# Splitting the PE transposes of the query blocks and of the second residual pass into two 64-row transposes

A Trainium2 kernel in raw Bass, reviewed for correctness before it was run.

## The reference

~~~python
import math
import jax, jax.numpy as jnp
from jax import lax
import numpy as np
D_MODEL = 2048
BATCH = 1
SEQ = 256
DEPTH = 1
CHUNK = 64
EPS = 1e-6
MIX_WIDTH = D_MODEL
RET_HEAD_DIM = 128
RET_WIDTH = MIX_WIDTH // 2
RET_HEADS = RET_WIDTH // RET_HEAD_DIM
ROPE_BASE = 10000.0
SWA_HEAD_DIM = 64
SWA_WIDTH = MIX_WIDTH - RET_WIDTH
SWA_HEADS = SWA_WIDTH // SWA_HEAD_DIM
SWA_GQA_RATIO = 8
SWA_KV_HEADS = SWA_HEADS // SWA_GQA_RATIO
SWA_WINDOW = 128
WINDOW_CHUNKS = SWA_WINDOW // CHUNK
RET_COLS = 4 * RET_WIDTH
SWA_Q_COLS = SWA_HEADS * SWA_HEAD_DIM
SWA_KV_COLS = SWA_KV_HEADS * SWA_HEAD_DIM
SWA_COLS = SWA_Q_COLS + 2 * SWA_KV_COLS
IN_COLS = RET_COLS + SWA_COLS
D_FF = ((8 * D_MODEL // 3 + 255) // 256) * 256
CONV_WIDTH = 3
NEG_INF = -1e30
kernel_name = "hybrid_retention_swa_sink_convglu"
def rms_norm(x, g):
    xf = x.astype(jnp.float32)
    y = xf * lax.rsqrt(jnp.mean(xf * xf, axis=-1, keepdims=True) + EPS)
    return (y * g.astype(jnp.float32)).astype(x.dtype)
def rotary(x, pos):
    d = x.shape[-1]
    half = d // 2
    inv_freq = ROPE_BASE ** (-jnp.arange(half, dtype=jnp.float32) / half)
    ang = pos[:, None] * inv_freq[None, :]
    cos = jnp.cos(ang)[None, :, None, :]
    sin = jnp.sin(ang)[None, :, None, :]
    xf = x.astype(jnp.float32)
    x1, x2 = xf[..., :half], xf[..., half:]
    return jnp.concatenate([x1 * cos - x2 * sin, x1 * sin + x2 * cos], axis=-1).astype(x.dtype)
def retention(q, k, v, g, gn_gain):
    B, T, H, d = q.shape
    NC = T // CHUNK
    log_gamma = jnp.log1p(-jnp.exp2(-5.0 - jnp.arange(H, dtype=jnp.float32)))
    idx = jnp.arange(CHUNK, dtype=jnp.float32)
    decay_intra = jnp.exp(log_gamma[:, None, None] * jnp.abs(idx[:, None] - idx[None, :]))
    decay_q = jnp.exp((idx[:, None] + 1.0) * log_gamma[None, :])
    decay_k = jnp.exp((CHUNK - 1.0 - idx)[:, None] * log_gamma[None, :])
    decay_chunk = jnp.exp(CHUNK * log_gamma)
    qc = q.reshape(B, NC, CHUNK, H, d)
    kc = k.reshape(B, NC, CHUNK, H, d)
    vc = v.reshape(B, NC, CHUNK, H, d)
    s = jnp.einsum('bnqhd,bnkhd->bnhqk', qc, kc) * decay_intra[None, None]
    o_intra = jnp.einsum('bnhqk,bnkhe->bnqhe', s, vc)
    def step(S, inp):
        qi, ki, vi = inp
        o = jnp.einsum('bqhd,bhde->bqhe', qi, S) * decay_q[None, :, :, None]
        S = S * decay_chunk[None, :, None, None] + jnp.einsum(
            'bkhd,bkhe->bhde', ki * decay_k[None, :, :, None], vi)
        return S, o
    S0 = jnp.zeros((B, H, d, d), jnp.float32)
    xs = (jnp.moveaxis(qc, 1, 0), jnp.moveaxis(kc, 1, 0), jnp.moveaxis(vc, 1, 0))
    _, o_inter = lax.scan(step, S0, xs)
    o = (o_intra + jnp.moveaxis(o_inter, 0, 1)).astype(jnp.float32).reshape(B, T, H, d)
    mu = jnp.mean(o, axis=-1, keepdims=True)
    var = jnp.mean(jnp.square(o - mu), axis=-1, keepdims=True)
    on = ((o - mu) * lax.rsqrt(var + EPS)).reshape(B, T, H * d) * gn_gain.astype(jnp.float32)
    return (jax.nn.silu(g.astype(jnp.float32)) * on).astype(q.dtype)
def swa_sink_attention(q, k, v, sinks):
    B, T, Hq, d = q.shape
    Hkv = k.shape[2]
    G = Hq // Hkv
    NC = T // CHUNK
    W = WINDOW_CHUNKS
    qc = q.reshape(B, NC, CHUNK, Hkv, G, d)
    kc = k.reshape(B, NC, CHUNK, Hkv, d)
    vc = v.reshape(B, NC, CHUNK, Hkv, d)
    pad = ((0, 0), (W - 1, 0), (0, 0), (0, 0), (0, 0))
    kp = jnp.pad(kc, pad)
    vp = jnp.pad(vc, pad)
    kb = jnp.concatenate([kp[:, j:j + NC] for j in range(W)], axis=2)
    vb = jnp.concatenate([vp[:, j:j + NC] for j in range(W)], axis=2)
    key_chunk = jnp.arange(NC)[:, None] - (W - 1) + (jnp.arange(W * CHUNK) // CHUNK)[None, :]
    valid = key_chunk >= 0
    s = jnp.einsum('bnqhgd,bnkhd->bhgnqk', qc, kb).astype(jnp.float32) * (d ** -0.5)
    s = jnp.where(valid[None, None, None, :, None, :], s, NEG_INF)
    sink = sinks.astype(jnp.float32).reshape(Hkv, G)[None, :, :, None, None, None]
    m = jnp.maximum(jnp.max(s, axis=-1, keepdims=True), sink)
    p = jnp.exp(s - m)
    denom = jnp.sum(p, axis=-1, keepdims=True) + jnp.exp(sink - m)
    pn = (p / denom).astype(v.dtype)
    o = jnp.einsum('bhgnqk,bnkhd->bnqhgd', pn, vb)
    return o.reshape(B, T, Hq * d)
def causal_depthwise_conv(a, w, b):
    F = a.shape[-1]
    y = lax.conv_general_dilated(
        a, w.reshape(CONV_WIDTH, 1, F).astype(a.dtype),
        window_strides=(1,), padding=[(CONV_WIDTH - 1, 0)],
        dimension_numbers=('NWC', 'WIO', 'NWC'), feature_group_count=F)
    return y + b
def setup_inputs(seed: int = 0) -> dict:
    key = jax.random.key(seed)
    ks = jax.random.split(key, 13)
    f32 = jnp.float32
    nrm = lambda k, shape: jax.random.normal(k, shape, f32)
    return {
        "x": nrm(ks[0], (BATCH, SEQ, D_MODEL)),
        "ln1": 1.0 + 0.02 * nrm(ks[1], (DEPTH, D_MODEL)),
        "w_in": nrm(ks[2], (DEPTH, D_MODEL, IN_COLS)) * D_MODEL ** -0.5,
        "b_swa": 0.02 * nrm(ks[3], (DEPTH, SWA_COLS)),
        "ret_gn": 1.0 + 0.02 * nrm(ks[4], (DEPTH, RET_WIDTH)),
        "sinks": nrm(ks[5], (DEPTH, SWA_HEADS)),
        "w_out": nrm(ks[6], (DEPTH, MIX_WIDTH, D_MODEL)) * MIX_WIDTH ** -0.5,
        "ln2": 1.0 + 0.02 * nrm(ks[7], (DEPTH, D_MODEL)),
        "w_ffn_in": nrm(ks[8], (DEPTH, D_MODEL, 2 * D_FF)) * D_MODEL ** -0.5,
        "conv_w": nrm(ks[9], (DEPTH, CONV_WIDTH, D_FF)) * CONV_WIDTH ** -0.5,
        "conv_b": 0.02 * nrm(ks[10], (DEPTH, D_FF)),
        "w_ffn_out": nrm(ks[11], (DEPTH, D_FF, D_MODEL)) * D_FF ** -0.5,
        "ln_f": 1.0 + 0.02 * nrm(ks[12], (D_MODEL,)),
    }
def reference(x, ln1, w_in, b_swa, ret_gn, sinks, w_out, ln2, w_ffn_in, conv_w, conv_b, w_ffn_out, ln_f):
    B, T, _ = x.shape
    pos = jnp.arange(T, dtype=jnp.float32)
    for l in range(DEPTH):
        h = rms_norm(x, ln1[l])
        p = h @ w_in[l]
        rq, rk, rv, rg = jnp.split(p[..., :RET_COLS], 4, axis=-1)
        sp = p[..., RET_COLS:] + b_swa[l]
        sq = sp[..., :SWA_Q_COLS]
        sk = sp[..., SWA_Q_COLS:SWA_Q_COLS + SWA_KV_COLS]
        sv = sp[..., SWA_Q_COLS + SWA_KV_COLS:]
        rq = rotary(rq.reshape(B, T, RET_HEADS, RET_HEAD_DIM), pos) * (RET_HEAD_DIM ** -0.5)
        rk = rotary(rk.reshape(B, T, RET_HEADS, RET_HEAD_DIM), pos)
        rv = rv.reshape(B, T, RET_HEADS, RET_HEAD_DIM)
        r_out = retention(rq, rk, rv, rg, ret_gn[l])
        s_out = swa_sink_attention(
            sq.reshape(B, T, SWA_HEADS, SWA_HEAD_DIM),
            sk.reshape(B, T, SWA_KV_HEADS, SWA_HEAD_DIM),
            sv.reshape(B, T, SWA_KV_HEADS, SWA_HEAD_DIM),
            sinks[l])
        mix = jnp.concatenate([r_out, s_out.astype(r_out.dtype)], axis=-1)
        x = x + mix @ w_out[l]
        h = rms_norm(x, ln2[l])
        u = h @ w_ffn_in[l]
        a, b = jnp.split(u, 2, axis=-1)
        a = causal_depthwise_conv(a, conv_w[l], conv_b[l])
        x = x + (jax.nn.gelu(a, approximate=False) * b) @ w_ffn_out[l]
    return rms_norm(x, ln_f)
_drawn_inputs = setup_inputs
def setup_inputs(seed=0):
    import zlib
    import numpy as np
    out = dict(_drawn_inputs(seed))
    spreads = {}
    factors = {'ln1': 2.961,
     'b_swa': 12.85,
     'ret_gn': 6.66,
     'sinks': 64.0,
     'ln2': 10.507,
     'conv_b': 14.99,
     'ln_f': 8.467}
    for name, (base, spread) in spreads.items():
        noise = np.random.default_rng([zlib.crc32(name.encode()), seed]).standard_normal(out[name].shape)
        drawn = base * np.exp(spread * noise) if base else spread * noise
        out[name] = __import__('jax').numpy.asarray(drawn.astype(out[name].dtype))
    for name, factor in factors.items():
        out[name] = (out[name] * factor).astype(out[name].dtype)
    return out
~~~

## The kernel before

This version passed the check below.

Parts that the change does not touch are left out, as marked.

~~~python
from contextlib import ExitStack
import numpy as np
import concourse.bass as bass
from concourse import mybir
F32 = mybir.dt.float32
F32R = mybir.dt.float32r
BF16 = mybir.dt.bfloat16
I32 = mybir.dt.int32
ALU = mybir.AluOpType
ACT = mybir.ActivationFunctionType
AX_X = mybir.AxisListType.X
P = 128
D_MODEL = 2048
SEQ = 256
TOK = SEQ // P
KT = D_MODEL // P
COLS = 512
EPS = 1e-6
CHUNK = 64
RET_HEADS = 8
RET_DIM = 128
RET_WIDTH = RET_HEADS * RET_DIM
SWA_HEADS = 16
SWA_DIM = 64
SWA_KV = 2
PAIRS = SWA_HEADS // 2
SWA_Q0 = 4 * RET_WIDTH
SWA_KV0 = SWA_Q0 + SWA_HEADS * SWA_DIM
KV_COLS = 2 * SWA_KV * SWA_DIM
WINDOW = 2 * CHUNK
D_FF = 5632
GROUPS = D_FF // COLS
FT = COLS // P
BLOCKS = D_MODEL // COLS
NEG = -1e30
ROOT_MAGIC = float(0x5F3759DF)
ROOT_STEPS = 9
LAST_STEPS = 6
WARM_UP = 8
KEEP_WARM = 10
RAW = 8
SPLIT = 4
KV_TILE = 0
Q_TILE = KV_TILE + 4
HEAD_TILE = Q_TILE + 16
OUT_TILE = HEAD_TILE + 8 * RET_HEADS
FFN_TILE = OUT_TILE + 8 * BLOCKS
GROUP_TILES = 16
DOWN_TILE = FFN_TILE + GROUP_TILES * GROUPS
FFT = D_FF // P
TILES = DOWN_TILE + 2 * FFT
PAIR_RING = 3
DOWN_PAIRS = FFT // 2
LAST_PAIR = 2 * DOWN_PAIRS - 1
S_PAIRS = list(range(3, 18, 2))
S_SLOT = {pair: i for i, pair in enumerate(S_PAIRS)}
S_SUMS = 4
X_ADDS = 6
X_OUT_AT = (20, 43)
GAIN_AT = 18
C_LN1 = 0
C_LN2 = C_LN1 + KT
C_GN = C_LN2 + KT
C_QB = C_GN + RET_HEADS
C_CB = C_QB + PAIRS
C_W01 = C_CB + D_FF // P
C_W2 = C_W01 + 2 * (D_FF // P)
N_COLS = C_W2 + D_FF // P
COL_SETS = [(C_LN1, C_LN2), (C_LN2, C_W01), (C_W01, C_W2), (C_W2, N_COLS)]
OUT_ROWS = [(0, 1), (2, 3), (4, 5), (8, 9), (10, 12), (13, 14), (6, 11), (7, 15)]
OUT_NEEDS = [6, 6, 6, 6, 6, 6, 7, 8]
Y_PARTS0 = [slice(0, 1024), slice(1024, 2048)]
Y_PARTS1 = [slice(0, 1280), slice(1280, 2048)]
LAST_BANKS = [(2, 0), (3, 0), (2, 1), (3, 1)]
OUT_ORDER = ([(0, t) for t in range(7)] + [(1, t) for t in range(7)] + [(0, 7), (1, 7)]
             + [(b, t) for b in (2, 3) for t in range(8)])
TURN_AFTER = {17: 0, 19: 1, 26: 2}
def is_seven(pair):
    return pair % DOWN_PAIRS in S_SLOT
def sevens_before(pair):
    return sum(is_seven(p) for p in range(pair))
def is_head_tile(n):
    return HEAD_TILE <= n < OUT_TILE
def landed_value(n):
    return 16 * sum(2 if is_head_tile(m) else 1 for m in range(n % RAW, n + 1, RAW))
def build(nc, x, ln1, w_in, b_swa, ret_gn, sinks, w_out, ln2, w_ffn_in, conv_w, conv_b, w_ffn_out,
          ln_f, ident_in, rope_in, mask_in, decay_in, y):
# ... lines 88 to 95 left out
    with ExitStack() as ctx:
        def sb(name, shape, dt=F32, scope=ctx):
            return scope.enter_context(nc.sbuf_tensor(name, shape, dt))
        def sem(name):
            return ctx.enter_context(nc.semaphore(name))
        ident = sb("ident", [P, P])
        cols = sb("cols", [P, N_COLS])
        sumsq = sb("sumsq", [P, TOK, BLOCKS])
# ... lines 104 to 107 left out
        to_2048 = sb("to_2048", [P, 72])
        x_res = sb("x_res", [P, TOK, D_MODEL])
        raw = sb("raw", [P, RAW, 2 * COLS])
        w_hi = sb("w_hi", [P, SPLIT, 2 * COLS], F32R)
        w_lo = sb("w_lo", [P, SPLIT, 2 * COLS], F32R)
        part1 = ctx.enter_context(ExitStack())
        def s1(name, shape, dt=F32):
            return sb(name, shape, dt, part1)
        h_both = s1("h_both", [P, KT, 2, SEQ], F32R)
        h_hi, h_lo = h_both[:, :, 0, :], h_both[:, :, 1, :]
# ... lines 118 to 121 left out
        mask = s1("mask", [P, TOK * WINDOW])
        under_decay = s1("under_decay", [P, CHUNK])
        decay = s1("decay", [P, RET_HEADS, 2 * P])
        kv_bias = s1("kv_bias", [P, KV_COLS])
        neg_sink = s1("neg_sink", [P, SWA_HEADS])
        proj = s1("proj", [P, 2, TOK, 4, P])
        rot_a = s1("rot_a", [P, TOK, 2, P])
        rot_b = s1("rot_b", [P, TOK, 2, P])
# ... lines 130 to 155 left out
        r_denom = s1("r_denom", [P, 4])
        x_squares = proj[:].rearrange("p a t g n -> p (a t g n)")
        part1.close()
        w_hi_third = sb("w_hi_third", [P, 2, 2 * COLS], F32R)
# ... lines 160 to 181 left out
        def pair_hi(r):
            return (w_hi[:, 0:2, :], w_hi[:, 2:4, :], w_hi_third[:])[r % PAIR_RING]
        def pair_lo(r):
            return (w_lo[:, 0:2, :], w_lo[:, 2:4, :], w_lo_third[:])[r % PAIR_RING]
        def pair_raw(r):
            n = (DOWN_TILE + 2 * r) % RAW
            return raw[:, n:n + 2, :]
        def part_hi(r):
            return (g_hi[:, 0], g_hi[:, 1], g_hi_third[:])[r % PAIR_RING]
        def part_lo(r):
            return (g_lo[:, 0], g_lo[:, 1], g_lo_third[:])[r % PAIR_RING]
        def g_pair(r):
            kt = 2 * (r % DOWN_PAIRS)
            return g_tok[:, kt:kt + 2, :].rearrange("p k (t n) -> p (k t) n", t=TOK)
        rstd_wide = proj[:, 1].rearrange("p t g n -> p (t g n)")[:, 0:TOK * P].rearrange("p (t n) -> p t n", t=TOK)
        squares = proj[:, 0].rearrange("p t g n -> p (t g n)")[:, 0:COLS].rearrange("p (a n) -> p a n", a=2)
        acc0, acc1, bank_s, bank_tr = (ctx.enter_context(nc.psum_tensor(name, [P, 2, COLS], F32))
                                       for name in ("acc0", "acc1", "bank_s", "bank_tr"))
        acc = [[pair[:, t, :] for t in range(TOK)] for pair in (acc0, acc1)]
        bank_s0, bank_s1, bank_t, bank_r = bank_s[:, 0, :], bank_s[:, 1, :], bank_tr[:, 0, :], bank_tr[:, 1, :]
        turn_banks = [bank_s0, bank_s1, bank_t, bank_r]
        a_banks, b_banks = (acc0, bank_s), (acc1, bank_tr)
        raw_landed = [sem(f"raw_landed{r}") for r in range(RAW)]
# ... lines 205 to 303 left out
        def _(sp):
            def free_raw(n):
                if not isinstance(n, int) or n >= RAW:
                    sp.wait_ge(lo_ready, n - RAW + 1)
            def load(n, slot, source):
                free_raw(n)
                sp.dma_start(raw[:, slot, :].rearrange("p (t n) -> p t n", n=source.shape[-1]),
                             source).then_inc(raw_landed[slot], 16)
            def load_head(n, slot, head, k):
                free_raw(n)
# ... lines 314 to 335 left out
            for c in range(BLOCKS):
                own = slice(c * COLS, (c + 1) * COLS)
                sp.dma_start(x_res[:, :, own], x_v[:, :, own]).then_inc(x_landed[c], 16)
                if c < 2:
                    load_kv(KV_TILE + c)
# ... lines 341 to 353 left out
                        n = HEAD_TILE + 8 * j + k
                        load_head(i * 16 + n, n % RAW, i * 2 + j, k)
            for n in range(OUT_TILE, FFN_TILE):
                load_out(n)
            for k in range(8):
                load_up(FFN_TILE + k, (FFN_TILE + k) % RAW, k, 0)
            for k in range(8):
                load_up(FFN_TILE + 8 + k, (FFN_TILE + 8 + k) % RAW, k, D_FF)
            with sp.Fori(0, GROUPS - 1) as f:
                n = FFN_TILE + GROUP_TILES
                for k in range(8):
                    load_up(f * GROUP_TILES + (n + k), (n + k) % RAW, k, f * COLS + COLS)
                for k in range(8):
                    load_up(f * GROUP_TILES + (n + 8 + k), (n + 8 + k) % RAW, k, f * COLS + (COLS + D_FF))
            for m in range(16):
                load_down_static(m)
            for m in range(16, 2 * FFT):
                load_down_static(m)
                if m == 2 * (DOWN_PAIRS + 14) + 1:
                    sp.wait_ge(g_lo_ready, DOWN_PAIRS + 12)
                    sp.dma_start(lnf_row[:], ln_f.partition_broadcast(P)).then_inc(lnf_landed, 16)
            for t, part, ready, count in ((0, Y_PARTS0[0], y_by_act, 1), (0, Y_PARTS0[1], y_by_act, 2),
                                          (1, Y_PARTS1[0], y_by_dve, 1)):
                sp.wait_ge(ready, count)
                sp.dma_start(y_v[:, t, part], y_tok[:, t, part]).then_inc(y_stored, 16)
            sp.wait_ge(y_stored, 4 * 16)
        @block.tensor
        def _(pe):
            mm, turn = nc.tensor.matmul, nc.tensor.transpose
            def three_pass(out, lhs_hi, lhs_lo, rhs_hi, rhs_lo, first, last):
                mm(out, lhs_hi, rhs_hi, start=first, stop=False, skip_group_check=True)
                mm(out, lhs_hi, rhs_lo, start=False, stop=False, skip_group_check=True)
                return mm(out, lhs_lo, rhs_hi, start=False, stop=last, skip_group_check=True)
            def half_tile(t, slot, banks, act_hi, act_lo, row_blocks, first, last):
                width = 2 * COLS // len(row_blocks)
                for q, kt in enumerate(row_blocks):
                    own, w = slice(t * P, (t + 1) * P), slice(q * width, (q + 1) * width)
                    ins = three_pass(banks[t][:, 0:width], act_hi[:, kt, own], act_lo[:, kt, own],
                                     w_hi[:, slot, w], w_lo[:, slot, w],
                                     first and q == 0, last and q == len(row_blocks) - 1)
                return ins
            def tile(n, slot, banks, act_hi, act_lo, row_blocks, first, last):
                pe.wait_ge(lo_ready, n + 1)
                half_tile(0, slot, banks, act_hi, act_lo, row_blocks, first, last)
                half_tile(1, slot, banks, act_hi, act_lo, row_blocks, first, last).then_inc(tile_used, 1)
            def x_turn(g, before):
                if g >= 4:
                    pe.wait_ge(h_lo_ready, before + g - 3)
                for q in range(2):
                    for t in range(TOK):
                        c = (2 * g + q) * P
                        ins = turn(turn_banks[g % 4][:, (2 * q + t) * P:(2 * q + t + 1) * P],
                                   x_res[:, t, c:c + P], ident[:])
                ins.then_inc(h_turned, 1)
            def cols_turn(i, bank):
                c0, c1 = COL_SETS[i]
                return turn(bank[:, c0:c1], rows[0:c1 - c0, i, :], ident[0:c1 - c0, 0:c1 - c0])
            def q_turn(b):
                pe.wait_ge(q_in_sbuf, TOK * (b + 1))
                if b:
                    pe.wait_ge(q_ready, FT)
                for pair in range(4):
                    for t in range(TOK):
                        out = turn_banks[pair // 2][:, (pair % 2) * SEQ + t * P:(pair % 2) * SEQ + (t + 1) * P]
                        ins = turn(out, proj[:, b, t, pair, :], ident[:])
                    ins.then_inc(q_turned, 1)
            pe.wait_ge(zeros_ready, 1)
            for _ in range(WARM_UP):
                mm(bank_r[:], zeros[:, 0:P], zeros, start=True, stop=True)
            pe.wait_ge(ident_landed, 16)
            pe.wait_ge(ln1_landed, 16)
            cols_turn(0, acc[0][0]).then_inc(cols_turned, 1)
            for m in range(4):
                for g in ((0, 1, 2, 3), (4, 5, 6, 7), (), ())[m]:
                    if g == 2:
                        for _ in range(KEEP_WARM):
                            mm(acc[0][1][:], zeros[:, 0:P], zeros, start=True, stop=True)
                    pe.wait_ge(x_landed[g // 2], 16)
                    x_turn(g, 0)
                pe.wait_ge(h_lo_ready, 2 * m + 2)
                tile(KV_TILE + m, m % SPLIT, acc[1], h_hi, h_lo, range(4 * m, 4 * m + 4), m == 0, m == 3)
                if m == 1:
                    pe.wait_ge(rows_landed, 6 * 16)
                    for i in (1, 2, 3):
                        ins = cols_turn(i, acc[0][1])
                    ins.then_inc(cols_turned, 1)
            pe.wait_ge(cols_ready, 2)
            for b in range(2):
                if b == 1:
                    pe.wait_ge(kv_ready, TOK)
                for k in range(8):
                    n = Q_TILE + 8 * b + k
                    tile(n, n % SPLIT, acc[b], h_hi, h_lo, (2 * k, 2 * k + 1), k == 0, k == 7)
                    if b == 0 and k == 3:
                        pe.wait_ge(k_dup_ready, 2)
                        for kv in range(SWA_KV):
                            for t in range(TOK):
                                ins = turn(bank_r[:, kv * SEQ + t * P:kv * SEQ + (t + 1) * P],
                                           k_dup[:, t, kv, :, :], ident[:])
                        ins.then_inc(k_turned, 1)
                    if b == 1 and k == 1:
                        q_turn(0)
            for k in range(8):
                n = HEAD_TILE + k
                if k == 0:
                    pe.wait_ge(q_in_sbuf, TOK)
                tile(n, n % SPLIT, acc[0], h_hi, h_lo, (2 * k, 2 * k + 1), k == 0, k == 7)
                if k == 1:
                    q_turn(1)
            def swa_scores(s, j):
                pe.wait_ge(q_now_ready, s + 1)
                for a in range(2):
                    own = slice(a * SWA_DIM, (a + 1) * SWA_DIM)
                    mm((bank_s0, bank_s1)[a][:, 0:WINDOW], q_now[own, j, 0:P], k_heads[own, j, 0:WINDOW],
                       start=True, stop=True)
                for a, chunk in ((0, 2), (1, 3), (0, 3), (1, 2)):
                    own = slice(a * SWA_DIM, (a + 1) * SWA_DIM)
                    queries = slice(chunk * CHUNK, (chunk + 1) * CHUNK)
                    ins = mm((bank_s0, bank_s1)[a][(chunk - 2) * CHUNK:(chunk - 1) * CHUNK, WINDOW:2 * WINDOW],
                             q_now[own, j, queries], k_heads[own, j, (chunk - 1) * CHUNK:(chunk + 1) * CHUNK],
                             start=True, stop=True)
                ins.then_inc(scores_done, 1)
            def qk_turn(s):
                pe.wait_ge(rot_ready, s + 1)
                for w in range(2):
                    for t in range(TOK):
                        ins = turn(bank_t[:, w * SEQ + t * P:w * SEQ + (t + 1) * P], qk_rot[:, t, w, :], ident[:])
                ins.then_inc(qk_turned, 1)
            def ret_scores(s):
# ... lines 483 to 486 left out
            def probs_turn(s):
                pe.wait_ge(probs_scaled, s + 1)
                for a in range(2):
                    turn(bank_s0[:, (2 * a) * P:(2 * a + 1) * P], probs[:, a, 0:P], ident[:])
                    ins = turn(bank_s0[:, (2 * a + 1) * P:(2 * a + 2) * P], probs[:, a, P:2 * P], ident[:])
                ins.then_inc(probs_turned, 1)
            def ret_values(s, j):
                pe.wait_ge(ret_p_ready, s * 2 + 2)
                pe.wait_ge(qk_t_ready, s + 1)
                mm(bank_t[:, 0:P], ret_p[:, 0:P], proj[:, j, 0, 2, :], start=True, stop=True)
                mm(bank_t[:, P:2 * P], ret_p[:, P:2 * P], proj[:, j, 0, 2, :], start=True, stop=False)
                mm(bank_t[:, P:2 * P], ret_p[:, 2 * P:3 * P], proj[:, j, 1, 2, :],
                   start=False, stop=True).then_inc(ret_done, 1)
            def swa_values(s, j):
                pe.wait_ge(p_t_ready, s + 1)
                pe.wait_ge(ret_p_ready, s * 2 + 2)
                if isinstance(s, int) or j == 0:
                    pe.wait_ge(shift_landed, 2 * 16)
                kv = slice(j * SWA_DIM, (j + 1) * SWA_DIM)
                v0 = SWA_KV * SWA_DIM + j * SWA_DIM
                def head(a, first, count):
                    return bank_r[a * SWA_DIM:(a + 1) * SWA_DIM, SEQ + first:SEQ + first + count]
                for a in range(2):
                    mm(head(a, 0, P), kv_tok[:, 0, v0:v0 + SWA_DIM], p_t[:, a, 0, :], start=True, stop=True)
                for a in range(2):
                    mm(head(a, 2 * CHUNK, CHUNK), v_shift[:, kv], p_t[:, a, 1, 0:CHUNK], start=True, stop=True)
                for a in range(2):
                    ins = mm(head(a, 3 * CHUNK, CHUNK), kv_tok[:, 1, v0:v0 + SWA_DIM], p_t[:, a, 1, CHUNK:P],
                             start=True, stop=True)
                ins.then_inc(swa_done, 1)
            def mix_turn(s):
                pe.wait_ge(ret_ready, s + 1)
                for t in range(TOK):
                    ins = turn(bank_r[:, t * P:(t + 1) * P], mix_tok[:, t, :], ident[:])
                ins.then_inc(mix_turned, 1)
            def attention_step(s, j, product):
# ... lines 523 to 533 left out
            def out_tile(n):
                b, t = OUT_ORDER[n - OUT_TILE]
                pe.wait_ge(mix_lo_ready, 2 * OUT_NEEDS[t])
                if t == 0:
                    if b < 2:
                        pe.wait_ge(head_in_sbuf, TOK * (RET_HEADS - 1 + b))
                    else:
                        pe.wait_ge(out_added, TOK * (b - 1))
                tile(n, n % SPLIT, acc[b % 2], mix_hi, mix_lo, OUT_ROWS[t], t == 0, t == 7)
# ... lines 543 to 578 left out
            def down_part(r, half, t, c, banks, first, last):
                own, block = slice(c * COLS, (c + 1) * COLS), 2 * half + t
                return three_pass(banks[c][:, t, :], part_hi(r)[:, block, :], part_lo(r)[:, block, :],
                                  pair_hi(r)[:, half, own], pair_lo(r)[:, half, own], first, last)
            def eight_products(r, banks, first=False, last=False):
                pe.wait_ge(g_lo_ready, r + 1)
                for half in range(2):
                    pe.wait_ge(lo_ready, DOWN_TILE + 2 * r + (half + 1 if r < 2 else 2))
                    for t in range(TOK):
                        for c in range(2):
                            ins = down_part(r, half, t, c, banks, first and half == 0, last and half == 1)
                    ins.then_inc(tile_used, 1)
            def seven_products(r, banks, others, first, last):
                hi_g, lo_g, hi_b, lo_b = part_hi(r), part_lo(r), pair_hi(r), pair_lo(r)
                left, right = slice(0, COLS), slice(COLS, 2 * COLS)
                def product(out, block, rhs_hi, rhs_lo, starts, stops):
                    return three_pass(out, hi_g[:, block, :], lo_g[:, block, :], rhs_hi, rhs_lo, starts, stops)
                pe.wait_ge(g_lo_ready, r + 1)
                pe.wait_ge(lo_ready, DOWN_TILE + 2 * r + 2)
# ... lines 598 to 605 left out
            def down_pair(r, banks, others):
                p = r % DOWN_PAIRS
                if is_seven(r):
                    seven_products(r, banks, others, p == S_PAIRS[0], p == S_PAIRS[-1])
                else:
                    eight_products(r, banks, p == 0, p == DOWN_PAIRS - 1)
            for k in range(8):
# ... lines 613 to 616 left out
                if k == 6:
                    pe.wait_ge(rstd_wide_ready, 1)
                    pe.wait_ge(h_lo_ready, KT)
                    for t in range(TOK):
                        ins = turn(bank_t[:, t * P:(t + 1) * P], rstd_wide[:, t, :], ident[:])
                    ins.then_inc(rstd_turned, 1)
            pe.wait_ge(rstd_row_ready, 1)
# ... lines 624 to 650 left out
        def _(act):
            run = nc.scalar.activation
            def hi(n, turn=0, tiles=0, landings=0):
                if n >= TILES:
                    return
                act.wait_ge(raw_landed[n % RAW], turn * landings + landed_value(n))
                if n >= SPLIT:
                    act.wait_ge(tile_used, turn * tiles + (n - SPLIT + 1))
                run(w_hi[:, n % SPLIT, :], raw[:, n % RAW, :], ACT.Copy).then_inc(hi_ready, 1)
            def turned_hi(g, column, count):
                act.wait_ge(h_turned, count)
                for q in range(2):
                    kt = 2 * g + q
                    ins = run(h_hi[:, kt, :], turn_banks[g % 4][:, q * SEQ:(q + 1) * SEQ], ACT.Copy,
                              scale=cols[:, column + kt:column + kt + 1])
                ins.then_inc(h_hi_ready, 1)
            def to_sbuf(parity, last_tile, ready):
                act.wait_ge(tile_used, last_tile + 1)
                for t in range(TOK):
                    run(proj[:, parity, t, :, :], acc[parity][t][:].rearrange("p (g n) -> p g n", g=4),
                        ACT.Copy, scale=rstd[:, t:t + 1]).then_inc(ready, 1)
            act.dma_start(ident[:], ident_in).then_inc(ident_landed, 16)
            act.dma_start(rows[0:KT, 0, :], ln1.rearrange("l (r n) -> (l r) n", n=P)).then_inc(ln1_landed, 16)
            act.wait_ge(zeros_ready, 1)
# ... lines 675 to 680 left out
            for t in range(TOK):
                hi(SPLIT + t)
                if t:
                    act.wait_ge(sumsq_ready, t)
                run(x_squares, x_res[:, t, :], ACT.Square, accum_out=sumsq[:, t, 0:1]).then_inc(sumsq_ready, 1)
            for n in range(SPLIT + TOK, Q_TILE + 12):
                hi(n)
# ... lines 688 to 696 left out
            def tanh_gate(s, j):
                act.wait_ge(head_in_sbuf, s * TOK + TOK)
                run(gate_t[:], proj[:, j, :, 3, :], ACT.Tanh, scale=0.5).then_inc(gate_t_ready, 1)
            def exp_scores(s):
                act.wait_ge(sink_in_ready, s + 1)
                for c in range(4):
                    b, a = divmod(c, 2)
                    keys = slice(b * WINDOW, (b + 1) * WINDOW)
                    run(probs[:, a, keys], probs[:, a, keys], ACT.Exp, bias=neg_max[:, c:c + 1],
                        accum_out=p_sum[:, c:c + 1]).then_inc(probs_ready, 1)
                run(sink_e[:], sink_in[:], ACT.Exp).then_inc(probs_ready, 1)
            def norm_probs(s):
                act.wait_ge(r_denom_ready, s + 1)
                for c in range(4):
                    b, a = divmod(c, 2)
                    keys = slice(b * WINDOW, (b + 1) * WINDOW)
                    ins = run(probs[:, a, keys], probs[:, a, keys], ACT.Copy, scale=r_denom[:, c:c + 1])
                ins.then_inc(probs_scaled, 1)
# ... lines 715 to 717 left out
            def probs_out(s):
                act.wait_ge(probs_turned, s + 1)
                run(p_t[:], bank_s0[:].rearrange("p (a b n) -> p a b n", a=2, b=2), ACT.Copy).then_inc(p_t_ready, 1)
            def mix_out(s, pair):
                act.wait_ge(swa_done, s + 1)
                act.wait_ge(mix_turned, s + 1)
                run(mix_hi[:, bass.ds(s, 1), :], bank_r[:, 0:SEQ].rearrange("p (o n) -> p o n", o=1), ACT.Copy,
                    scale=cols[:, bass.ds(s + C_GN, 1)]).then_inc(mix_hi_ready, 1)
                run(mix_hi[:, bass.ds(pair + RET_HEADS, 1), :],
                    bank_r[:, SEQ:2 * SEQ].rearrange("p (o n) -> p o n", o=1), ACT.Copy).then_inc(mix_hi_ready, 1)
            def attention_step(s, j, pair, split, last):
                split(0)
                tanh_gate(s, j)
# ... lines 731 to 741 left out
                if not last:
                    act.wait_ge(ret_done, s + 1)
                    to_sbuf(1 - j, s * 8 + (HEAD_TILE + 15), head_in_sbuf)
                mix_out(s, pair)
            ahead = HEAD_TILE + 8 + SPLIT
            with act.Fori(0, RET_HEADS // 2 - 1) as i:
                for j in range(2):
                    attention_step(i * 2 + j, j, i + 4 * j, lambda k: hi(ahead + 8 * j + k, i, 16, 64), False)
            for s in (RET_HEADS - 2, RET_HEADS - 1):
                attention_step(s, s % 2, s // 2 + 4 * (s % 2), lambda k: hi(ahead + 8 * s + k), s == RET_HEADS - 1)
            def square_sum(b, t, added, count, before):
                act.wait_ge(added, count)
                act.wait_ge(sumsq_ready, before)
                run(squares, x_res[:, t, b * COLS:(b + 1) * COLS].rearrange("p (a n) -> p a n", a=2),
                    ACT.Square, accum_out=sumsq[:, t, b:b + 1]).then_inc(sumsq_ready, 1)
            def last_square_sum(c, t, i):
                act.wait_ge(ffn_added, i + 1)
                act.wait_ge(sumsq_ready, TOK + TOK * BLOCKS + i)
                run(last_squares[:], x_res[:, t, c * COLS:(c + 1) * COLS].rearrange("p (a n) -> p a n", a=2),
                    ACT.Square, accum_out=sumsq[:, t, c:c + 1]).then_inc(sumsq_ready, 1)
            def turned_block(b):
# ... lines 763 to 772 left out
            def half_copy(banks, group, half, ready):
                own = slice(2 * half, 2 * half + 2)
                if half == 0 and banks is a_banks:
                    act.wait_ge(g_ready, group * 2)
# ... lines 777 to 798 left out
            def hi_pair(r):
# ... lines 800 to 806 left out
                if is_seven(r):
                    if k:
                        before = max(p for p in range(r) if is_seven(p))
                        act.wait_ge(tile_used, DOWN_TILE + 2 * (before + 1))
                    act.wait_ge(t_sum_ready, 4 * k + 4)
                    run(t_hi[:], t_sum[:], ACT.Copy).then_inc(t_hi_ready, 1)
            def b_copies(group, tiles_before):
                act.wait_ge(tile_used, tiles_before)
                for half in range(2):
                    half_copy(b_banks, group, half, b_copied)
            def up_group(group, n, turn, last=False):
                for k in range(GROUP_TILES):
                    if k == 0:
                        b_copies(group - 1, turn * GROUP_TILES + n)
                    if k == 8:
                        act.wait_ge(tile_used, turn * GROUP_TILES + (n + 8))
                        for half in range(2):
                            half_copy(a_banks, group, half, a_copied)
                    hi(n + k + SPLIT, turn, GROUP_TILES, 2 * 16)
                    if k in (9, 10):
                        tap2(group, k - 9)
# ... lines 828 to 874 left out
        def _(dve):
            tt, ts, stt = nc.vector.tensor_tensor, nc.vector.tensor_scalar, nc.vector.scalar_tensor_tensor
            def lo(n, turn=0, tiles=0):
                if n >= TILES:
                    return
                dve.wait_ge(hi_ready, turn * tiles + (n + 1))
                tt(w_lo[:, n % SPLIT, :], raw[:, n % RAW, :], w_hi[:, n % SPLIT, :].bitcast(F32),
                   ALU.subtract).then_inc(lo_ready, 1)
            def turned_lo(g, column, count):
                dve.wait_ge(h_hi_ready, count)
                for q in range(2):
                    kt = 2 * g + q
                    ins = stt(out=h_lo[:, kt, :], in0=turn_banks[g % 4][:, q * SEQ:(q + 1) * SEQ],
                              scalar=cols[:, column + kt:column + kt + 1], in1=h_hi[:, kt, :].bitcast(F32),
                              op0=ALU.mult, op1=ALU.subtract)
                ins.then_inc(h_lo_ready, 1)
            def inverse_root(call, value, out, last_done, own=slice(0, TOK)):
                steps = 0
                guess, less_half, product = root_y[:, own], root_h[:, own], root_t[:, own]
# ... lines 894 to 906 left out
                stt(out=out, in0=product, scalar=1.5, in1=guess, op0=ALU.add, op1=ALU.mult).then_inc(last_done, 1)
            def last_inverse_rms(t, before, count, which):
                own = slice(t, t + 1)
                guess, less_half, product = root_y[:, own], root_h[:, own], root_t[:, own]
                dve.wait_ge(sumsq_ready, before)
                nc.vector.reduce_sum(sq_sum[:, own], sumsq[:, own, 0:BLOCKS - 1], AX_X).then_inc(sq_sum_ready, 1)
                dve.wait_ge(sq_sum_ready, which - 1)
# ... lines 914 to 931 left out
                stt(out=rstd[:, own], in0=product, scalar=1.5, in1=guess, op0=ALU.add, op1=ALU.mult
                    ).then_inc(rstd_ready, 1)
            def inverse_rms(squares_counted, which, own=slice(0, TOK)):
                dve.wait_ge(sumsq_ready, squares_counted)
                if which == 1:
                    sums = sumsq[:, :, 0]
                else:
                    nc.vector.reduce_sum(sq_sum[:, own], sumsq[:, own, :], AX_X).then_inc(sq_sum_ready, 1)
                    dve.wait_ge(sq_sum_ready, which - 1)
                    sums = sq_sum[:, own]
                ts(meansq[:, own], sums, 1.0 / D_MODEL, EPS, ALU.mult, ALU.add).then_inc(meansq_ready, 1)
                dve.wait_ge(meansq_ready, which)
                inverse_root(0 if which == 1 else RET_HEADS + which - 1, meansq[:, own], rstd[:, own], rstd_ready, own)
            def cols_out(bank, c0, c1, which):
                dve.wait_ge(cols_turned, which)
# ... lines 947 to 976 left out
            for half in range(2):
                own = slice(64 * half, 64 * half + 64)
                nc.vector.tensor_copy(k_heads[own, :, :],
                                      bank_r[own, :].rearrange("p (v n) -> p v n", v=SWA_KV)).then_inc(k_ready, 1)
            def q_out(b):
                for pair in range(4 * b, 4 * b + 4):
                    dve.wait_ge(q_turned, 4 * b + 4)
                    c = pair % 2 * SEQ
                    ts(q_t[:, pair, :], turn_banks[pair % 4 // 2][:, c:c + SEQ],
                       cols[:, C_QB + pair:C_QB + pair + 1], SWA_DIM ** -0.5, ALU.add, ALU.mult).then_inc(q_ready, 1)
            for n in range(11, 18):
                lo(n)
# ... lines 989 to 1001 left out
            def mask_scores(s):
                dve.wait_ge(scores_done, s + 1)
                for a, bank in enumerate((bank_s0, bank_s1)):
                    tt(probs[:, a, :], bank[:, 0:TOK * WINDOW], mask[:], ALU.add).then_inc(masked, 1)
            def score_max(s, pair):
                dve.wait_ge(masked, s * 2 + 2)
                for b, keys in enumerate((slice(0, WINDOW), slice(WINDOW, 2 * WINDOW))):
                    nc.vector.reduce_max(row_max[:, 2 * b:2 * b + 2], probs[:, :, keys], AX_X).then_inc(row_max_ready, 1)
                sinks2 = neg_sink[:, bass.ds(pair * 2, 2)].unsqueeze(1).broadcast_to([P, TOK, 2])
                dve.wait_ge(row_max_ready, s * 2 + 2)
                stt(out=neg_max[:].rearrange("p (b a) -> p b a", b=TOK),
# ... lines 1013 to 1017 left out
            def rotate(s, j):
                dve.wait_ge(head_in_sbuf, s * TOK + TOK)
                tt(rot_a[:], proj[:, j, :, 0:2, :],
                   rope[:, :, 0:1, :].broadcast_to([P, TOK, 2, P]), ALU.mult).then_inc(rot_a_ready, 1)
                dve.wait_ge(rot_a_ready, s + 1)
                dve.wait_ge(rot_b_ready, s * 4 + 4)
                tt(qk_rot[:], rot_a[:], rot_b[:], ALU.add).then_inc(rot_ready, 1)
            def swish(s, j):
                dve.wait_ge(gate_t_ready, s + 1)
                stt(out=gate[:], in0=gate_t[:], scalar=1.0, in1=proj[:, j, :, 3, :],
                    op0=ALU.add, op1=ALU.mult).then_inc(gate_ready, 1)
            def denominators(s):
# ... lines 1030 to 1039 left out
            def group_norm(s, split):
# ... lines 1041 to 1052 left out
                for t in range(TOK):
                    ts(o_norm[:, t, :], bank_t[:, t * P:(t + 1) * P], o_mv[:, t, 0:1], o_rstd[:, t:t + 1],
                       ALU.subtract, ALU.mult).then_inc(o_norm_ready, 1)
            def mix_out(s, pair):
                dve.wait_ge(mix_hi_ready, s * 2 + 2)
                own, other = bass.ds(s, 1), bass.ds(pair + RET_HEADS, 1)
                stt(out=mix_lo[:, own, :], in0=bank_r[:, 0:SEQ].unsqueeze(1), scalar=cols[:, bass.ds(s + C_GN, 1)],
                    in1=mix_hi[:, own, :].bitcast(F32), op0=ALU.mult, op1=ALU.subtract).then_inc(mix_lo_ready, 1)
                tt(mix_lo[:, other, :], bank_r[:, SEQ:2 * SEQ].unsqueeze(1), mix_hi[:, other, :].bitcast(F32),
                   ALU.subtract).then_inc(mix_lo_ready, 1)
            def attention_step(s, j, pair, split):
                rotate(s, j)
                mask_scores(s)
# ... lines 1066 to 1134 left out
            def token_sums(k):
# ... lines 1136 to 1147 left out
                tt(out, in0, in1, op).then_inc(g_sums_ready, 1)
            def up_group(group, n, turn, last=False):
                for k in range(GROUP_TILES):
                    if k < 2:
# ... lines 1152 to 1229 left out
            def times_gain(c, t, count):
                own = slice(c * COLS, (c + 1) * COLS)
                dve.wait_ge(ffn_added, count)
                tt(y_tok[:, t, own], x_res[:, t, own], lnf_row[:, own], ALU.mult).then_inc(scaled, 1)
            for r in range(2, LAST_PAIR + 1):
                g_rest(r)
# ... lines 1236 to 1261 left out
        def _(pool):
            def query_copy(j, pair):
                nc.gpsimd.tensor_copy(q_now[:, j, :].unsqueeze(1), q_t[:, bass.ds(pair, 1), :]).then_inc(q_now_ready, 1)
            def attention_step(s, j, next_pair):
                pool.wait_ge(head_in_sbuf, s * TOK + TOK)
# ... lines 1267 to 1278 left out
            for source, at, count in ((ln2, C_LN2, KT), (ret_gn, C_GN, RET_HEADS), (conv_b, C_CB, D_FF // P)):
                pool.dma_start(rows[at - C_LN2:at - C_LN2 + count, 1, :],
                               source.rearrange("l (r n) -> (l r) n", n=P)).then_inc(rows_landed, 16)
            pool.dma_start(rows[C_QB - C_LN2:C_CB - C_LN2, 1, :],
                           b_swa_row[0:PAIRS * P].rearrange("(r n) -> r n", n=P)).then_inc(rows_landed, 16)
# ... lines 1284 to 1328 left out
_INS = ["x", "ln1", "w_in", "b_swa", "ret_gn", "sinks", "w_out", "ln2", "w_ffn_in", "conv_w", "conv_b",
        "w_ffn_out", "ln_f"]
def kernel(**inputs):
# ... lines 1332 to 1337 left out
    args = [nc.dram_tensor(name, a.shape, mybir.dt.from_np(a.dtype), kind="ExternalInput").ap()
            for name, a in arrays.items()]
    out = nc.dram_tensor("out_y", (1, SEQ, D_MODEL), F32, kind="ExternalOutput").ap()
# ... lines 1341 to 1344 left out
~~~

## The change

A new helper, `turn_halves`, replaces one 128x128 PE transpose by two transposes of 64 source rows each. Each half uses the matching 64x64 diagonal block of `ident` and fills its own 64 columns of the output. The halves sit in different row groups of the PE array, so they can overlap and shorten the transpose bursts. The helper is used in `q_turn` and in the second round of `x_turn` (`before` non-zero); the first round keeps the full transpose.

~~~diff
--- before.py
+++ after.py
@@ -395,16 +395,24 @@
             def tile(n, slot, banks, act_hi, act_lo, row_blocks, first, last):
                 pe.wait_ge(lo_ready, n + 1)
                 half_tile(0, slot, banks, act_hi, act_lo, row_blocks, first, last)
                 half_tile(1, slot, banks, act_hi, act_lo, row_blocks, first, last).then_inc(tile_used, 1)
+            def turn_halves(out, source):
+                for r in range(2):
+                    half = slice(r * CHUNK, (r + 1) * CHUNK)
+                    ins = turn(out[:, half], source[half, :], ident[half, half])
+                return ins
             def x_turn(g, before):
                 if g >= 4:
                     pe.wait_ge(h_lo_ready, before + g - 3)
                 for q in range(2):
                     for t in range(TOK):
                         c = (2 * g + q) * P
-                        ins = turn(turn_banks[g % 4][:, (2 * q + t) * P:(2 * q + t + 1) * P],
-                                   x_res[:, t, c:c + P], ident[:])
+                        out = turn_banks[g % 4][:, (2 * q + t) * P:(2 * q + t + 1) * P]
+                        if before:
+                            ins = turn_halves(out, x_res[:, t, c:c + P])
+                        else:
+                            ins = turn(out, x_res[:, t, c:c + P], ident[:])
                 ins.then_inc(h_turned, 1)
             def cols_turn(i, bank):
                 c0, c1 = COL_SETS[i]
                 return turn(bank[:, c0:c1], rows[0:c1 - c0, i, :], ident[0:c1 - c0, 0:c1 - c0])
@@ -414,9 +422,9 @@
                     pe.wait_ge(q_ready, FT)
                 for pair in range(4):
                     for t in range(TOK):
                         out = turn_banks[pair // 2][:, (pair % 2) * SEQ + t * P:(pair % 2) * SEQ + (t + 1) * P]
-                        ins = turn(out, proj[:, b, t, pair, :], ident[:])
+                        ins = turn_halves(out, proj[:, b, t, pair, :])
                     ins.then_inc(q_turned, 1)
             pe.wait_ge(zeros_ready, 1)
             for _ in range(WARM_UP):
                 mm(bank_r[:], zeros[:, 0:P], zeros, start=True, stop=True)
~~~

## The check

The check is the build for the chip, then a run in the instruction-level simulator with its race detector on. The run must end, and the outputs must be finite and agree with the reference within bounds. The ways it can end:

A. it passes
B. a data race: two accesses to the same memory (SBUF, PSUM or DRAM) that nothing orders, a PSUM bank conflict among them
C. a semaphore race: a wait that different increments can meet, or an increment or clear that is not ordered with a wait and can change what the wait sees
D. deadlock or hang: instructions wait on each other for ever, whether the build finds the cycle, the simulator stops, or the run times out
E. NaN or inf turns up in an output or on the way
F. wrong values: finite, but they differ from the reference by more than the check allows
G. a read of memory that was never written or still holds another tile's data, or an access out of bounds
H. the build refuses the kernel: no space, an operand or instruction that the hardware rules do not allow, or a check of the builder such as low-precision accumulation
I. the chip stops the program with an error

## The review, before the run

**Values and indices.** For `r` = 0 and 1, `half` is 0:64 and 64:128. `source[half, :]` is [64, 128] and `ident[half, half]` is the 64x64 identity on the same partitions. `out[:, half]` is [128, 64]. The product `source[half].T @ I` is columns `half` of the full transpose, so the two halves cover all 128 columns once. `cols_turn` already uses K below 128 with a matching square block of `ident`. `swa_scores` already uses operands starting at partition 64 with K=64 and M=128. Shapes and start partitions look legal.

**Semaphore counts.** `turn_halves` returns its second instruction. In `x_turn`, `ins` is the last of eight transposes, and `h_turned` still rises once per `g`. In `q_turn`, `q_turned` still rises once per pair, so four per call, against DVE's `dve.wait_ge(q_turned, 4 * b + 4)`. An increment on the last matmul covers the earlier ones, because PE matmuls complete in program order. `swa_scores` relies on the same fact with `scores_done`.

**Reuse of banks across engines.** `q_turn(1)` still waits for `q_ready` at `FT` = 4, the four reads of the first call. `x_turn` from `g` = 4 still waits for `before + g - 3`. No reader or writer on ACT or DVE moved. `x_res` and `proj` are read over the same bytes as before.

**Written bits.** Each transpose may clear the bits of its bank, but not the data. These transposes do not accumulate, and several already shared a bank, so the finished half keeps its values.

**Two row tiles in one PSUM bank.** This is the new hazard.
- The `r` = 0 transpose occupies PE rows 0-63 and the `r` = 1 transpose rows 64-127. Both write all 128 partitions of one bank.
- For `x_turn` that bank is `turn_banks[g % 4]`, and it receives eight transposes alternating row tile 0, 64, 0, 64 and so on.
- For `q_turn`, pairs 0 and 1 put eight such writes into `bank_s0`; pairs 2 and 3 put eight into `bank_s1`.
- Nothing stands between them: `ins = turn(out[:, half], source[half, :], ident[half, half])` is issued twice with no wait.

A full 128-row transpose uses every row group, so consecutive ones cannot run side by side. Two 64-row transposes in disjoint row groups can, and that overlap is the apparent purpose of the split.

The Trainium skill's PSUM page says that different row tiles may not access one PSUM bank at the same time, and that software must synchronise them. It reports a collision error from four fp32 columns per matmul upward; each half here writes 64. Disjoint columns are no defence, because the conflict is over bank and quadrant, and both halves cover all four quadrants. In-order starts and completions do not remove the overlap either: the Trainium skill's TensorE page measures row-tiled matmuls starting about 4 ns apart.

The existing code avoids this pattern. In `swa_scores`, `(bank_s0, bank_s1)[a]` binds the row tile `a` to its own bank in all six products, although two heads of 256 columns would fit one 512-column bank. `cols_turn` puts several transposes in one bank, but every operand starts at row 0, so those row groups overlap and serialise. No visible line of the passing version puts rows 0-63 and rows 64-127 into one bank without a wait.

The open question is whether the race detector tracks PE row tiles or treats all PE writes as ordered by program order. If it does the latter, the values are right and the version passes.

**Least trust.** The pair of `turn` calls in `turn_halves`, first executed in `q_turn(0)` on `bank_s0`. Alternating two banks, or a completion wait between the halves, would remove the conflict.

Chances: A 41%, B 48%, C 1%, D 1%, E 1%, F 2%, G 1%, H 3%, I 2%.

Forecast: B

## The result

The version failed with a data race.

~~~text
PsumBankConflict: PSUM bank conflict (core 0): PE WRITE(bank_s) and the earlier PE WRITE(bank_s) both use PSUM bank 4, partitions 0-31, and nothing orders them: the earlier instruction is PE instruction #275 and engine PE is only synchronized with PE instructions through #250. PSUM collision: two Tensor Engine matmuls from different row tiles (stationary operands at SBUF partitions 0 and 64, tiling mode 64x128) write the same PSUM bank quadrant (partitions 0-127 and 0-127) without ordering. The PE array runs different row tiles of one tiling mode concurrently; on trn2 this is NRT error 1004 (PSUM_COLLISION) at 4 or more fp32 columns per matmul and silently wrong sums at 1-2 columns. Order the two with a semaphore wait, or put them on different banks. (neuron-cc's scheduler fences such pairs, in a pass concourse does not run; Tile serializes the accesses to each PSUM bank.)
Prior Instruction I-1078 :  PE Matmult wait:S[q_in_sbuf]>=2 out=[dt.float32@bank_s_set:[[1024, 128], [1, 64]]] in=[dt.float32@ident_set:[[128, 64], [1, 64]], dt.float32@proj_set:[[2048, 64], [1, 128]]] start_tensor_calc=True stop_tensor_calc=True is_transpose=True tile_size=(64, 128) tile_position=(0, 0) 
Current Instruction I-1079 :  PE Matmult out=[dt.float32@bank_s_set+64:[[1024, 128], [1, 64]]] in=[dt.float32@ident_set+8256:[[128, 64], [1, 64]], dt.float32@proj_set+131072:[[2048, 64], [1, 128]]] start_tensor_calc=True stop_tensor_calc=True is_transpose=True tile_size=(64, 128) tile_position=(64, 0) 
~~~

## Why

`turn_halves` causes the fault. It issues `ins = turn(out[:, half], source[half, :], ident[half, half])` twice with nothing in between. For `r` = 0 the operands lie on partitions 0-63, so the transpose takes the row tile at (0, 0). For `r` = 1 they lie on 64-127, so it takes the row tile at (64, 0). Both write all 128 partitions of the same PSUM bank.

The two instructions in the message can be placed by arithmetic.
- The earlier one carries `wait:S[q_in_sbuf]>=2`. `q_turn` waits for `TOK * (b + 1)`, which is 2 for `b` = 0, so this is `q_turn(0)`. The first call of `q_turn` has no `q_ready` wait.
- Its output is `bank_s` at offset 0 and its source is `proj` at offset 0, which gives `pair` = 0, `t` = 0, `r` = 0.
- The later one writes `bank_s` at +64 and reads `ident` at 64·128 + 64 = 8256. It reads `proj` at 64·2048 = 131072, since a `proj` row holds 2·2·4·128 = 2048 elements. That is `r` = 1 of the same transpose.
- `acc0` and `acc1` are declared first with two banks each, so the first half of `bank_s` is bank 4, as the message says.

The later instruction carries no wait, and the tool reports PE as synchronised with itself only through #250, before the earlier instruction #275. In-order issue does not count as order here, because the array runs different row tiles of one tiling mode concurrently. The written columns are disjoint (0-63 and 64-127), but the conflict is judged by bank and partition quadrant.

In the version before, `ins = turn(out, proj[:, b, t, pair, :], ident[:])` used all 128 rows. Consecutive transposes then occupied the same rows, and that version passed.

The pair in the message is only the first. In `q_turn`, pairs 0 and 1 put eight half transposes with alternating row tiles into `bank_s0`, and pairs 2 and 3 put eight into `bank_s1`. The end of one transpose (`r` = 1) also meets the start of the next (`r` = 0). In `x_turn` with `before` non-zero, eight alternate in `turn_banks[g % 4]`. The run ended before showing whether those are reported too.

The message reports no fault in the legality of the new code's shapes, in the identity blocks or in the `h_turned` and `q_turned` counts.

No repair is shown. The smallest one the evidence supports is to restore the full transposes in `q_turn` and in `x_turn`, which gives back the version that passed. That removes the two row tiles that `turn_halves` puts into one bank, so it cures the fault and does not merely quiet the check. Restoring only `q_turn` would leave the same pattern in `x_turn`.

To keep half transposes (not run), each change of row tile within a bank needs a semaphore wait on the earlier transpose or an explicit drain, or the two halves need different banks. Different banks would also need the ACT and DVE readers changed, since they read each transposed block as contiguous columns of one bank. Waits would take away the overlap between the two tiles.

The evidence does not settle whether the values would have been right without the conflict.

## On a chip

Yes, by the Trainium skill's PSUM page: on trn2, two unordered TensorE writes from different row tiles of one tiling mode into one bank and quadrant raise the collision error 1004 at four or more fp32 columns per matmul, and each half here covers 64 columns. The tool message says the same; this kernel was not run on a chip.

## The review in hindsight

The review named both the cause and the letter. The deciding step was to treat the two halves as separate row tiles of the PE array: "Both write all 128 partitions of one bank", with "Nothing stands between them". It then closed the two tempting excuses. Disjoint columns do not help, because the conflict is over bank and quadrant, and in-order start and completion does not prevent overlap.

The comparison with `swa_scores` was good evidence from the passing code, since there each row tile has its own bank. The place it trusted least, `q_turn(0)` on `bank_s0`, is exactly where the tool stopped.

It left open whether the race detector tracks PE row tiles, which kept A at 41%. The message answers that: it prints the tiling mode and both stationary start partitions.

## What to carry to other kernels

When a PE matmul or transpose is split along its contraction rows, list the start partition of each part's operands and the PSUM bank each part writes. Parts from different row tiles of one tiling mode may run concurrently, so, where their outputs share a partition quadrant, they need different banks, or a semaphore wait or an explicit drain between them. PE program order and disjoint columns do not protect them.
